# A change to a kernel

A Trainium2 kernel in raw Bass. Each change is traced through the code before it is run; then its result is given, and at the end why.

## The inputs

From the reference program:

~~~python
D_MODEL = 1024
BATCH = 1
SEQ = 512
DEPTH = 1
DEC_BATCH = 8
DEC_SEQ = 4
PAST_LEN = 2048
PAGE_SIZE = 128
D_MIX = D_MODEL
D_HGRN = D_MIX // 2
H_HGRN = 4
DK_HGRN = D_HGRN // H_HGRN
DV_HGRN = D_HGRN // H_HGRN
D_FOX = D_MIX - D_HGRN
H_FOX = 8
DH_FOX = D_FOX // H_FOX
D_FF = 2816
CHUNK_HGRN = 64
Q_BLOCK = 128
EPS = 1e-6
TINY = 1e-30
NEG = -1e30
D_IN = 4 * D_HGRN + 3 * D_FOX + H_FOX
kernel_name = 'hymba_hgrn2_fox_macaron_step'
_drawn_inputs = setup_inputs
def setup_inputs(seed: int = 0) -> dict:
    key = jax.random.key(seed)
    ks = jax.random.split(key, 24)
    n_pages = PAST_LEN // PAGE_SIZE
    n_used = DEC_BATCH * n_pages
    n_pool = n_used + max(1, n_used // 4)
    nrm = jax.random.normal
    f32 = jnp.float32
    page_table = jax.random.permutation(ks[0], n_pool)[:n_used].reshape(DEC_BATCH, n_pages).astype(jnp.int32)
    return {
        'x_prompt': nrm(ks[1], (BATCH, SEQ, D_MODEL), f32),
        'x_sample': nrm(ks[2], (DEC_BATCH, DEC_SEQ, D_MODEL), f32),
        'cache_k': nrm(ks[3], (DEPTH, n_pool, PAGE_SIZE, H_FOX, DH_FOX), f32),
        'cache_v': nrm(ks[4], (DEPTH, n_pool, PAGE_SIZE, H_FOX, DH_FOX), f32),
        'cache_logf': jax.nn.log_sigmoid(3.0 + nrm(ks[5], (DEPTH, n_pool, PAGE_SIZE, H_FOX), f32)),
        'state_hgrn': 0.5 * nrm(ks[6], (DEPTH, DEC_BATCH, H_HGRN, DK_HGRN, DV_HGRN), f32),
        'page_table': page_table,
        'norm_ffn1': 1.0 + 0.02 * nrm(ks[7], (DEPTH, D_MODEL), f32),
        'ffn1_w_in': nrm(ks[8], (DEPTH, D_MODEL, 2 * D_FF), f32) * D_MODEL ** -0.5,
        'ffn1_w_out': nrm(ks[9], (DEPTH, D_FF, D_MODEL), f32) * D_FF ** -0.5,
        'norm_mix': 1.0 + 0.02 * nrm(ks[10], (DEPTH, D_MODEL), f32),
        'w_in_mix': nrm(ks[11], (DEPTH, D_MODEL, D_IN), f32) * D_MODEL ** -0.5,
        'hgrn_lb': nrm(ks[12], (DEPTH, D_HGRN), f32),
        'fox_f_bias': 3.0 + 0.5 * nrm(ks[13], (DEPTH, H_FOX), f32),
        'hgrn_out_gain': 1.0 + 0.02 * nrm(ks[14], (DEPTH, D_HGRN), f32),
        'fox_out_gain': 1.0 + 0.02 * nrm(ks[15], (DEPTH, D_FOX), f32),
        'w_out_mix': nrm(ks[16], (DEPTH, D_MIX, D_MODEL), f32) * D_MIX ** -0.5,
        'norm_ffn2': 1.0 + 0.02 * nrm(ks[17], (DEPTH, D_MODEL), f32),
        'ffn2_w_in': nrm(ks[18], (DEPTH, D_MODEL, 2 * D_FF), f32) * D_MODEL ** -0.5,
        'ffn2_w_out': nrm(ks[19], (DEPTH, D_FF, D_MODEL), f32) * D_FF ** -0.5,
        'norm_final': 1.0 + 0.02 * nrm(ks[20], (D_MODEL,), f32),
    }
def setup_inputs(seed=0):
    import zlib
    import numpy as np
    out = dict(_drawn_inputs(seed))
    spreads = {}
    factors = {'norm_ffn1': 4.959,
     'hgrn_out_gain': 8.0,
     'fox_out_gain': 5.144,
     'norm_ffn2': 8.0,
     'norm_final': 2.963}
    for name, (base, spread) in spreads.items():
        noise = np.random.default_rng([zlib.crc32(name.encode()), seed]).standard_normal(out[name].shape)
        drawn = base * np.exp(spread * noise) if base else spread * noise
        out[name] = __import__('jax').numpy.asarray(drawn.astype(out[name].dtype))
    for name, factor in factors.items():
        out[name] = (out[name] * factor).astype(out[name].dtype)
    return out
~~~

## The kernel

This version passes the check below. Parts that the changes do not touch are left out, as marked.

~~~python
from contextlib import ExitStack
import numpy as np
import concourse.bass as bass
from concourse import mybir
F32 = mybir.dt.float32
F32R = mybir.dt.float32r
I32 = mybir.dt.int32
U8 = mybir.dt.uint8
ACT = mybir.ActivationFunctionType
ALU = mybir.AluOpType
AX_X = mybir.AxisListType.X
ds = bass.ds
P = 128
EPS = 1e-6
TINY = 1e-30
NEG = -1e30
D = 1024
SEQ = 512
DB, DS_ = 8, 4
# ... lines 20 to 22 left out
TT = SEQ // P
# ... lines 24 to 27 left out
H_HG, H_FX, DH = 4, 8, 64
# ... lines 29 to 31 left out
PAGES, PAGE, N_POOL = 16, 128, 160
PAST = PAGES * PAGE
UC = 2 * P
SLOT = max(CHUNKS) * UC
SCALE = DH ** -0.5
assert sum(CHUNKS) == KF and all(c % 2 == 0 for c in CHUNKS) and SEQ % P == 0
def build(nc, io):
    y_prompt, y_sample, k_prompt, v_prompt, lf_prompt, s_prompt, k_sample, v_sample, lf_sample, s_sample = io["outs"]
    ctx = ExitStack()
    with ctx:
        ROW = 4 * T
# ... lines 43 to 48 left out
        def at(name, shape, dt, offset):
            size = int(np.prod(shape[1:])) * (1 if dt == U8 else 4)
            assert offset + size <= END, (name, offset + size, END)
            return nc.alloc_sbuf_tensor_at(name, shape, dt, offset=offset)
        top = [C0]
# ... lines 54 to 81 left out
        SQ_AT = top[0]
# ... lines 83 to 87 left out
        ident = const("ident", [P, P])
# ... lines 89 to 94 left out
        ps = ctx.enter_context(nc.psum_tensor("ps", [P, 8, 512], F32))
        def sem(name):
            return ctx.enter_context(nc.semaphore(name))
# ... lines 98 to 149 left out
        T_Q, T_F, T_I, T_G, T_FQ, T_FK, T_FV = (4 * n for n in range(7))
        LEVELS = tuple(range(7))
        NL = len(LEVELS)
        DIAG = NL
# ... lines 154 to 159 stand in the diff
        hg_gain = const("hg_gain", [P, H_HG])
# ... lines 161 to 165 left out
        page_row = const("page_row", [1, P], I32)
# ... lines 167 to 173 stand in the diff
        iota_done, mask_step = sem("iota_done"), sem("mask_step")
        lb_step = sem("lb_step")
        def mix_tile(base, i, parts=slice(0, P), cols=slice(0, T)):
# ... lines 177 to 254 left out
            def after(self, step, turn=0):
                return turn * len(self.steps) + (self.steps.index(step) + 1)
        SETS, SET_PAGES = 4, 4
        K_RING, V_RING = 3, 6
        HEAD_AT = [2 + 8 * i for i in range(H_HG)]
        FOX_AT = 37
        UNIT_TILES = ((0, 1), (2,), (3,))
        UNITS = H_FX * len(UNIT_TILES)
        TURNS = 76
        KEYS_BY_SCALAR = 36
        AUG_Q, AUG_K, AUG = slice(64, 64 + H_FX), slice(96, 96 + H_FX), 96 + H_FX
        B_KT, B_S, B_O, B_M, B_L, B_C, B_D = 0, 2, 3, 4, 5, 6, 7
        M_NEW, M_CUM, M_LF, M_PT, M_PTN, M_MAX, M_TOP, M_SUM, M_OUT = 0, 0, 64, 0, 256, 0, 0, 0, 0
        NR = DS_ * H_FX
        def unit_at(u):
            return FOX_AT + u + u // 6
# ... lines 271 to 293 left out
        M_AT = [RING + n * 4 * SLOT for n in range(6)]
        G_AT = [a + 4 * KD * UC for a in M_AT]
        class Area:
            def __init__(self, start, size):
                self.top, self.end = start, start + size
            def take(self, name, shape, dt=F32):
                t = at(name, shape, dt, self.top)
                self.top += (int(np.prod(shape[1:])) * 4 + 31) // 32 * 32
                assert self.top <= self.end, (name, self.top - self.end)
                return t
# ... lines 304 to 307 left out
        d_kT = at("d_keysT", [P, 2, 2, SET_PAGES * PAGE], F32, M_AT[3])
        area = Area(M_AT[4], 4 * KD * UC)
        d_sfx = [area.take(f"d_suffix{n}", [P, 4 * PAGE]) for n in range(2)]
        d_p = area.take("d_prob", [P, 4 * PAGE])
        tmp = area.take("mix_tmp", [P, SEQ])
        area = Area(M_AT[5], 4 * KD * UC)
# ... lines 314 to 321 left out
        area = Area(row(0), 8 * ROW)
# ... lines 323 to 331 left out
        area = Area(row(8), 4 * ROW)
        s_S0 = area.take("s_states", [P, H_HG, DB // 2, P])
        s_o = area.take("s_out", [P, P])
        area = Area(row(12), 4 * ROW)
# ... lines 336 to 345 left out
        s_ss, s_ms, s_r, s_t = (const(f"s_norm_{n}", [P, 1]) for n in ("sum", "mean", "root", "step"))
        v_nat = at("v_nat", [P, TT, D_FX], F32, row(8))
        k_st = [at(f"k_staged{n}", [P, D_FX], F32, row(12) + n * 4 * D_FX) for n in range(4)]
        area = Area(row(2 * KD + T_I), 4 * ROW)
        q_aug = [area.take(f"q_aug{j}", [AUG, SEQ]) for j in range(2)]
        k_aug = [area.take(f"k_aug{j}", [AUG, SEQ]) for j in range(2)]
        area = Area(row(2 * KD + T_F), 4 * ROW)
        o_nat = area.take("o_nat", [P, TT, D_FX])
# ... lines 354 to 360 stand in the diff
        fs_q, fs_m, fs_r = (at(f"sample_norm_{n}", [P, NJ, NS], F32, row(2 * KD + T_F) + 4 * P * n) for n in range(3))
        d_lf = at("d_log_f", [P, PAGE * H_FX], F32, T0)
        d_inc = at("d_log_f_sums", [P, H_FX, PAGE], F32, T0 + 4 * PAGE * H_FX)
        d_tot = at("d_page_sums", [P, H_FX], F32, T0 + 8 * PAGE * H_FX)
        d_vn = at("d_new_values", [P, D_FX], F32, SUMSQ_AT)
        d_nb = const("d_new_bias", [NR, DB * (NS + DS_)])
# ... lines 367 to 369 left out
        d_selx = const("d_step_rows", [P, P // H_FX])
# ... lines 371 to 377 stand in the diff
        assert 12 * P + 8 * NR + 4 * NS <= 4 * T
        d_causal = const("d_causal", [NR, DS_])
        d_mx = const("d_max", [P, 4])
# ... lines 381 to 384 left out
        hk_ready, hq_upd, hk_upd, hT_upd, hl_done, hp_done = (sem(f"hg_{n}") for n in (
# ... lines 386 to 392 left out
        s_dve = Steps("s_dve", "f zero k q diag lv0 uq0 t2 lv1 uq1 t4 x0 o0 S00 S01 S02 S03 intra "
                      "x1 o1 sum S10 S11 S12 S13 ms r2 r3 r4 gain fin")
        s_pool = Steps("s_pool", "uk0 uk1 vw00 vw01 dec00 vw02 dec01 vw03 dec02 dec03 "
                       "vw10 vw11 dec10 vw12 dec11 vw13 dec12 dec13")
        s_pe = Steps("s_pe", "v lv0 lv1 kt x0 vn st00 st01 st02 st03 intra x1 st10 st11 st12 st13 y")
# ... lines 398 to 400 left out
        v_stored = sem("v_stored")
# ... lines 402 to 408 stand in the diff
        dc_step = sem("dc_step")
        dvn_zero = sem("dvn_zero")
        lf_landed, lf_scan, tot_done, suf_ready, suf_stored = (sem(n) for n in (
            "lf_landed", "lf_scan", "tot_done", "suf_ready", "suf_stored"))
        dk_landed = [sem(f"dk_landed{n}") for n in range(K_RING)]
# ... lines 414 to 421 stand in the diff
        ls_step, lsB_done, w_step = sem("ls_step"), sem("lsB_done"), sem("w_step")
# ... lines 423 to 439 left out
        def later_pages_tensor(pe):
            pe.wait_ge(lf_scan, H_FX + 1)
            pe.wait_ge(mix_consts, 1)
            pe.matmul(LATER, d_later[:, :], d_tot[:, :], start=True, stop=True, skip_group_check=True).then_inc(tot_done, 1)
# ... lines 444 to 446 left out
        def suffix_vector(dve):
            dve.wait_ge(lf_scan, H_FX + 2)
            nc.vector.tensor_tensor(d_inc[:, :, :], d_tot[:, :].rearrange("p (h o) -> p h o", o=1)
                                    .to_broadcast([P, H_FX, PAGE]), d_inc[:, :, :], ALU.subtract).then_inc(suf_ready, 1)
        def suffix_store(sp):
# ... lines 452 to 458 stand in the diff
                f = mix_tile(T_F, i)
                nc.vector.tensor_scalar(f, f, one_lb[:, i:i + 1], lb[:, i:i + 1], ALU.mult, ALU.add).then_inc(f_ready, 1)
# ... lines 461 to 464 left out
        def page_load(sp, page, cache, dst, landed):
            sp.dma_start(dst, cache[0, ds(page, 1)].rearrange("o s h d -> (o s) (h d)")).then_inc(landed, 16)
        def key_set(sp, n, pages):
            b, s = divmod(n, SETS)
# ... lines 469 to 473 left out
        def value_pair(sp, w, pages):
            b, half, k = VALUE_PAIRS[w]
            dst, landed, _ = value_slot(w)
# ... lines 477 to 483 stand in the diff
                sp.dma_start(s_S0[:, h, :, :], io["state_hgrn"][0, hb * 4:hb * 4 + 4, h].rearrange("b k v -> k b v"))\
                    .then_inc(S0_landed, 16)
        def states_out(sp, hb, h):
            sp.wait_ge(s_dve.sem, s_dve.after(f"S{hb}{h}"))
            sp.dma_start(s_sample[0, hb * 4:hb * 4 + 4, h].rearrange("b k v -> k b v"), s_S0[:, h, :, :])\
                .then_inc(Sn_stored, 16)
        def mix_sync(sp):
# ... lines 491 to 494 left out
            sp.wait_ge(mm_done, 2 * P_MIX_OUT - 1)
# ... lines 496 to 502 stand in the diff
                b, i = divmod(x, 8)
                if x % 2 and x // 2 + K_RING < DB * SETS:
                    sp.wait_ge(kT_done, 2 * x + 2)
# ... lines 506 to 518 left out
                        value_pair(sp, FREED_BY[w], pages)
                if x == 60:
# ... lines 521 to 528 stand in the diff
                        if x == STATE_AT[hb] + 2 + h:
                            states_out(sp, hb, h)
# ... lines 531 to 592 left out
        def heads_tensor(pe, x):
            for i in range(H_HG):
# ... lines 595 to 607 left out
                if n == 8:
                    pe.wait_ge(h_act.sem, h_act.after("kn", i))
                    for c in range(TT):
                        mm = pe.matmul(ps[:, B_C, c * P:(c + 1) * P], h_kn[:, c, :], h_v[:, c, :], start=True, stop=True,
                                       skip_group_check=True)
                    mm.then_inc(h_pe.sem, 1)
                if n == 10:
# ... lines 615 to 617 left out
                    for c in range(TT):
                        o = ps[:, B_C, c * P:(c + 1) * P]
                        mm = pe.matmul(o, h_sc[i % 2][:, c * P:(c + 1) * P], h_v[:, c, :], start=True, stop=(c == 0),
                                       skip_group_check=True)
                        if c:
                            mm = pe.matmul(o, h_Q[i % 2][:, c * P:(c + 1) * P], h_S[:, c - 1, :], start=False, stop=True,
                                           skip_group_check=True)
# ... lines 625 to 713 left out
        def fox_scores_tensor(pe, x):
            for u in range(UNITS):
# ... lines 716 to 727 left out
                c0 = 0
# ... lines 729 to 732 left out
        def fox_tensor(pe, x):
            for u in range(UNITS):
# ... lines 735 to 747 left out
                if x == unit_at(u) + 3:
# ... lines 749 to 755 left out
                    for t in tiles:
                        for s in range(t + 1):
                            mm = pe.matmul(ps[:, B_C, t * DH:(t + 1) * DH], probT[u % 2][:, k * P:(k + 1) * P],
                                           v_nat[:, s, h * DH:(h + 1) * DH], start=(s == 0), stop=(s == t),
                                           skip_group_check=True)
# ... lines 761 to 789 left out
        def rows_tensor(pe, x):
            b, i = divmod(x, 8)
            if x == 3:
                pe.wait_ge(dc_step, 1)
                pe.wait_ge(fx_step, 7)
                pe.matmul(ps[:, B_M, M_CUM:M_CUM + NS], d_e8[:, :], fx_cum[:, SEQ:T], start=True, stop=True,
                          skip_group_check=True)
                for n in range(TT + 1):
                    mm = pe.transpose(ps[0:N_TOK[n], B_M, M_LF + n * H_FX:M_LF + (n + 1) * H_FX],
                                      fx_lf[:, n * P:n * P + N_TOK[n]], ident[0:H_FX, 0:H_FX])
                mm.then_inc(lft_done, 1)
# ... lines 801 to 807 stand in the diff
                for j in range(NJ):
                    mm = pe.matmul(ps[0:NR, B_M, M_NEW:M_NEW + NS], d_q[b % 2][:, j * NR:(j + 1) * NR],
                                   pT[:, T_FK + j, SEQ:T], start=(j == 0), stop=(j == NJ - 1), skip_group_check=True)
                mm.then_inc(new_done, 1)
# ... lines 812 to 825 left out
            if i == 4 and 1 <= b <= DB:
# ... lines 827 to 829 left out
                pe.matmul(ps[:, B_M, M_TOP:M_TOP + 1], d_top[:, :], ones[0:1, 0:1], start=True, stop=True,
                          skip_group_check=True).then_inc(topB_done, 1)
            if i == 5 and 1 <= b <= DB:
                pe.wait_ge(ls_step, 2 * b)
                pe.matmul(ps[:, B_M, M_SUM:M_SUM + 1], d_rows[:, :], d_ls[:, 3:4], start=True, stop=True,
                          skip_group_check=True).then_inc(lsB_done, 1)
# ... lines 836 to 843 left out
        def outputs_tensor(pe, x):
            for c in range(DB):
                if x == OUT_AT[c]:
# ... lines 847 to 851 left out
                    for j in range(NJ):
                        mm = pe.matmul(ps[:, B_M, M_OUT + j * NR:M_OUT + (j + 1) * NR], d_o[:, j * P:(j + 1) * P],
                                       d_w[c % 2][:, :], start=True, stop=True, skip_group_check=True)
                    mm.then_inc(oT_done, 1)
        OUT_AT = [8 * b + 19 for b in range(DB - 1)] + [70]
        def products_tensor(pe, x):
            def scores(y, k):
                n, j = y // 2, 2 * (y % 2) + k
                b, s = divmod(n, SETS)
                half, pp = divmod(s, 2)
                for q in range(2):
# ... lines 863 to 869 stand in the diff
                pe.wait_ge(landed, count)
# ... lines 871 to 885 left out
            if active:
                by_act, by_dve = keys_copied(y)
                pe.wait_ge(kc_act, by_act)
                if by_dve:
                    pe.wait_ge(kc_dve, by_dve)
                b, i = divmod(y, 8)
# ... lines 892 to 896 left out
            for w, (b, half, k) in values_of(x):
# ... lines 898 to 913 stand in the diff
                levels_tensor(pe, x)
# ... lines 915 to 930 left out
        def heads_scalar(act, x):
            for i in range(H_HG):
# ... lines 933 to 955 left out
                if n == 13:
                    act.wait_ge(hn_v, 4 * i + 4)
                    for c in range(TT):
                        nc.scalar.activation(h_kn[:, c, :], ps[:, B_C, c * P:(c + 1) * P], ACT.Copy,
                                             scale=h_r[:, c:c + 1]).then_inc(h_act.sem, 1)
# ... lines 961 to 974 left out
                act.wait_ge(s_dve.sem, s_dve.after("sum"))
# ... lines 976 to 997 left out
        def fox_stage_scalar(act, x):
            for h in range(H_FX):
                if x == (FOX_AT - 2 if h < 2 else unit_at(3 * (h - 2) + 2) + 1):
# ... lines 1001 to 1005 left out
                    nc.scalar.activation(q_aug[j][0:DH, :], pT[j * DH:(j + 1) * DH, T_FQ + h // 2, 0:SEQ], ACT.Copy,
                                         scale=SCALE).then_inc(q_staged, 1)
        def fox_copy_scalar(act, x):
            for u in range(UNITS):
                if x == unit_at(u) + 3:
                    n = sum(t + 1 for t in UNIT_TILES[u % 3]) * P
# ... lines 1012 to 1014 left out
                    nc.scalar.activation(probT[u % 2][:, 0:n], ps[:, B_D, 0:n], ACT.Copy).then_inc(fpt_copied, 1)
            for j in range(NJ):
                if x == NORM_AT[j] + 7 - 2 * (j == NJ - 1):
# ... lines 1018 to 1024 stand in the diff
                    c0 = 0
                    if u >= 2:
                        act.wait_ge(fpt_done, u - 1)
                    for t in UNIT_TILES[r]:
# ... lines 1029 to 1038 stand in the diff
                    act.wait_ge(fo_scaled, 4 * j + 4)
                    if j:
                        act.wait_ge(fn_v, 6 * j - 5)
                    nc.scalar.activation(tmp[:, :].rearrange("p (t d) -> p t d", t=TT), o_nat[:, :, j * P:(j + 1) * P],
                                         ACT.Square).then_inc(fn_sq, 1)
                if n == 2:
                    act.wait_ge(fn_v, 6 * j + 2)
# ... lines 1046 to 1051 stand in the diff
                if b >= 2:
                    act.wait_ge(qk_done, (b - 1) * 16)
                    act.wait_ge(new_done, b - 1)
                for p in range(2):
                    half = slice(p * DH, (p + 1) * DH)
# ... lines 1057 to 1067 stand in the diff
                    act.wait_ge(pt_done[half], b)
                    act.wait_ge(ls_step, 2 * b)
                rows = slice(half * 2 * NR, (half + 1) * 2 * NR)
                nc.scalar.activation(d_p[rows, :], ps[rows, B_S, :], ACT.Exp, bias=d_sm[rows, 1:2],
                                     accum_out=d_ls[rows, 0:1]).then_inc(dexp[half], 1)
                if half == 0:
                    nc.scalar.activation(d_pn[:, :], d_pn[:, :], ACT.Exp, bias=d_sm[0:NR, 1:2],
                                         accum_out=d_ls[0:NR, 1:2]).then_inc(dexp[0], 1)
            def copy_probsT(b, half):
# ... lines 1077 to 1079 left out
                nc.scalar.activation(d_pT[b % 2][:, half, :, :].rearrange("s p r -> s (p r)"),
                                     ps[:, B_M, M_PT:M_PT + 8 * NR], ACT.Copy).then_inc(pt_copied[half], 1)
                if half == 0:
                    nc.scalar.activation(d_pTn[b % 2][0:NS, :], ps[0:NS, B_M, M_PTN:M_PTN + NR], ACT.Copy)\
                        .then_inc(pt_copied[0], 1)
            def copy_out(b, half):
# ... lines 1086 to 1088 left out
                rows = slice((1 - half) * 2 * NR, (2 - half) * 2 * NR)
                nc.scalar.activation(d_o[rows, :], ps[rows, B_O, :], ACT.Copy).then_inc(oc_done[half], 1)
# ... lines 1091 to 1100 stand in the diff
                probabilities(b - 1, 1)
            for c in range(DB):
# ... lines 1103 to 1111 left out
            if i == 4 and 1 <= b <= DB:
                act.wait_ge(dd_step, b)
                nc.scalar.activation(d_sm[:, 3:4], d_sm[:, 2:3], ACT.Exp, scale=-1.0).then_inc(de_done, 1)
        COPY_AT = [(8 * b + 13, 8 * b + 17) for b in range(DB - 1)] + [(67, 69)]
        def forget_scalar(act, x):
            if x == 0:
                act.wait_ge(fx_step, 3)
                nc.scalar.activation(fx_t[:, :], fx_t[:, :], ACT.Exp).then_inc(fx_step, 1)
                act.wait_ge(fx_step, 4)
                nc.scalar.activation(fx_t[:, :], fx_t[:, :], ACT.Ln, bias=1.0).then_inc(fx_step, 1)
        def mix_scalar(act, split_hi):
            act.preload_act_table_set("natural_log_exp_and_others")
            for x in range(TURNS):
# ... lines 1125 to 1130 stand in the diff
                fox_scalar(act, x)
                if 66 <= x < 70:
                    i = x - 66
                    act.wait_ge(hfin, H_HG)
                    if i == 0:
                        act.wait_ge(s_dve.sem, s_dve.after("fin"))
                    nc.scalar.activation(o_hi[:, i, :], pT[:, T_G + i, :], ACT.Copy).then_inc(hh_hi, 1)
                if x == 72:
                    act.wait_ge(kT_done, 4 * DB * SETS)
                    act.wait_ge(qk_done, 4 * DB * SETS)
# ... lines 1141 to 1148 left out
        def forget_vector(dve, x):
# ... lines 1150 to 1156 left out
            if x == 1:
# ... lines 1158 to 1162 left out
                nc.vector.tensor_tensor_scan(fx_cum[:, :], fx_reset[:, :], fx_lf[:, :], 0.0, ALU.mult,
                                             ALU.add).then_inc(fx_step, 1)
        def rows_vector(dve, x):
            if x == 2:
                nc.vector.tensor_copy(d_e8[:, :].rearrange("k (a h) -> k a h", h=H_FX),
                                      ident[0:H_FX, 0:H_FX].rearrange("k (o h) -> k o h", o=1)
                                      .to_broadcast([H_FX, P // H_FX, H_FX])).then_inc(dc_step, 1)
                nc.vector.tensor_reduce(d_selx[:, :], ident[:, :].rearrange("p (a h) -> p a h", h=H_FX), AX_X, ALU.add)\
                    .then_inc(dc_step, 1)
# ... lines 1172 to 1189 stand in the diff
                nc.vector.tensor_copy(lf_nat[:, 0:TT, :], ps[:, B_M, M_LF:M_LF + TT * H_FX]
# ... lines 1191 to 1197 stand in the diff
                                        ALU.mult).then_inc(dc_step, 1)
# ... lines 1199 to 1205 stand in the diff
                n = x - HEAD_AT[i]
                K, Q = h_K[i % 2], h_Q[i % 2]
                if n == -1:
                    dve.wait_ge(hl_done, 8 * i + 1)
                    dve.wait_ge(sc_zero, 2)
                    if i:
                        dve.wait_ge(hp_done, 8 * i)
                    nc.vector.memset(settled[:, DIAG:DIAG + 1], 0.0)
                    nc.vector.copy_predicated(h_sc[i % 2][:, :], hg_mask[:, DIAG, :], ps[:, B_L, :]).then_inc(hp_done, 1)
# ... lines 1215 to 1265 left out
        def states_vector(dve, x):
# ... lines 1267 to 1342 left out
            if x == 28:
                went("gain", "y")
                three = s_F[:, :].rearrange("p (h t) -> p h t", h=H_HG)
                nc.vector.tensor_tensor(three, ps[:, B_D, 0:P].rearrange("p (h t) -> p h t", h=H_HG),
                                        hg_gain[:, :].rearrange("p (h o) -> p h o", o=1).to_broadcast([P, H_HG, NS]),
                                        ALU.mult).then_inc(s_dve.sem, 1)
                own("gain")
                g = pT[:, T_G:T_G + H_HG, SEQ:T]
                nc.vector.tensor_tensor(g, g, three, ALU.mult).then_inc(s_dve.sem, 1)
        def fox_stage_vector(dve, x):
            for h in range(H_FX):
                if x == (FOX_AT - 2 if h < 2 else unit_at(3 * (h - 2) + 2) + 1):
# ... lines 1355 to 1357 left out
                    else:
# ... lines 1359 to 1364 stand in the diff
                    dve.wait_ge(fs_exp, TT * h + TT)
                    nc.vector.reciprocal(fx_inv[:, :], fx_sum[:, h % 2, :]).then_inc(fo_scaled, 1)
                    dve.wait_ge(fo_scaled, 2 * h + 1)
                    dve.wait_ge(fpv_done, 3 * h + 3)
                    nc.vector.tensor_tensor(o_nat[:, :, h * DH:(h + 1) * DH],
# ... lines 1370 to 1391 stand in the diff
                    dve.wait_ge(fn_sq, j + 1)
                    nc.vector.tensor_reduce(fn_ss[:, :, :].rearrange("p t a -> p (t a)"),
                                            tmp[:, :].rearrange("p (a d) -> p a d", d=DH), AX_X, ALU.add).then_inc(fn_v, 1)
                    dve.wait_ge(fn_v, 6 * j + 1)
                    nc.vector.tensor_scalar(fn_ms[:, :, :], fn_ss[:, :, :], 1.0 / DH, EPS, ALU.mult, ALU.add)\
# ... lines 1397 to 1412 left out
        def fox_lo_vector(dve, x):
            for j in range(NJ):
                if x == NORM_AT[j] + 7 - 2 * (j == NJ - 1):
# ... lines 1416 to 1418 left out
                        dve.wait_ge(k_stored[1], 16 * 2)
# ... lines 1420 to 1440 stand in the diff
                    .then_inc(mx_step, 1)
            if i == 5 and b < DB:
# ... lines 1443 to 1452 stand in the diff
                    dve.wait_ge(pt_done[0], b)
                nc.vector.tensor_tensor(d_pn[:, :], ps[0:NR, B_M, M_NEW:M_NEW + NS], d_nb[:, b * NS:(b + 1) * NS],
                                        ALU.add).then_inc(sn_done, 1)
                dve.wait_ge(sn_done, b + 1)
                nc.vector.tensor_reduce(d_mx[0:NR, 1:2], d_pn[:, :], AX_X, ALU.max).then_inc(snm_done, 1)
            if i == 3 and 1 <= b <= DB:
                dve.wait_ge(mxT_done, b)
                nc.vector.tensor_reduce(d_top[:, 0:NR], ps[0:1, B_M, M_MAX:M_MAX + P].rearrange("o (g r) -> o r g", r=NR),
                                        AX_X, ALU.max).then_inc(top_step, 1)
# ... lines 1462 to 1491 left out
        def sums_vector(dve, x):
            b, i = divmod(x, 8)
            if i == 4 and 1 <= b <= DB:
# ... lines 1495 to 1498 left out
                nc.vector.tensor_tensor(d_ls[:, 2:3], d_ls[:, 0:1], d_ls[:, 1:2], ALU.add).then_inc(ls_step, 1)
# ... lines 1500 to 1502 left out
        def mix_vector(dve, split_lo):
# ... lines 1504 to 1507 left out
                nc.vector.memset(h_sc[n][:, :], 0.0).then_inc(sc_zero, 1)
# ... lines 1509 to 1514 stand in the diff
                heads_vector(dve, x)
# ... lines 1516 to 1519 left out
                if 69 <= x < 73:
                    i = x - 69
                    dve.wait_ge(hh_hi, i + 1)
                    dve.wait_ge(fpv_done, UNITS)
                    dve.wait_ge(v_stored, 16 * (TT + 1))
# ... lines 1525 to 1531 stand in the diff
            dve.wait_ge(oF_done, 2 * DB)
            o = oF[:, T_FV:T_FV + NJ, SEQ:T]
            flat_m = fs_m[:, :, :].rearrange("p j t -> p (j t)")
            gain = fx_gain[:, :].rearrange("p (j o) -> p j o", o=1).to_broadcast([P, NJ, NS])
            nc.vector.tensor_tensor(fs_q[:, :, :], o, o, ALU.mult).then_inc(fs_v, 1)
            dve.wait_ge(fs_ss, 1)
            nc.vector.tensor_scalar(flat_m, ps[:, B_L, 0:NJ * NS], 1.0 / DH, EPS, ALU.mult, ALU.add).then_inc(fs_v, 1)
# ... lines 1539 to 1589 left out
                pool.wait_ge(s_pe.sem, s_pe.after("lv1"))
# ... lines 1591 to 1612 left out
        def mix_gpsimd(pool):
            pool.wait_ge(ff_done, 1)
            nc.gpsimd.memset(d_vn[:, :], 0.0).then_inc(dvn_zero, 1)
            for x in range(TURNS):
                levels_gpsimd(pool, x)
                states_gpsimd(pool, x)
                if x == FOX_AT - 5:
# ... lines 1620 to 1624 left out
                    for j in range(2):
# ... lines 1626 to 1635 stand in the diff
        @block.sync
# ... lines 1637 to 1904 left out
        def _(dve):
# ... lines 1906 to 2029 left out
            with dve.Fori(1, MIX_PAIRS - 1) as i:
# ... lines 2031 to 2037 stand in the diff
            dve.wait_ge(ff_done, 1)
            nc.vector.tensor_tensor(halves(ffT[:, :]), ps[0:H_FX, 2:4, 0:HALF], rstd[0:H_FX, :, :],
# ... lines 2040 to 2054 left out
        def _(pool):
# ... lines 2056 to 2060 left out
            def squares(stage, x_wait):
                for d in range(KD):
# ... lines 2063 to 2071 left out
                    add = nc.gpsimd.tensor_tensor(sumsq[:, :], sumsq[:, :], sq[:, :], ALU.add)
# ... lines 2073 to 2097 left out
~~~

## The check

Each version is built for the chip and then run in the instruction-level simulator with its race detector on. The run must end, and the outputs must be finite and agree with the reference within bounds. A version can fail by a data race, a semaphore race, a deadlock, NaN or inf, wrong values, a read of memory that it has not written, or a refusal by the build. The simulator fills memory that was never written with NaN and refuses most reads of bytes that still belong to an earlier tile. The race detector takes semaphore waits and drains, with what follows from them, as order. Queue order serves between TensorE's matmuls and transposes, except in the row-tile case below; on another engine it does not order a compute instruction's write after an earlier compute instruction's read, whatever the distance. It also counts as data races, when nothing orders them, two engines on one PSUM bank and 32-partition quadrant, reads included; two matmuls from different row tiles of one tiling mode into one bank and quadrant; and two Pool instructions in which different Q7 cores both read or both write the same 16 partitions, the cores being counted from each operand's start partition. A wait on an engine's compute instruction covers its earlier compute instructions. Most reads of SBUF or PSUM bytes last written under another tensor's name are refused, padding included.

## Change 1, to the kernel above

~~~diff
--- before.py
+++ after.py
@@ -154,6 +154,7 @@
         NJ = D_FX // P
         neg_mask = const("neg_mask", [P, P])
         fx_reset = const("fx_reset", [H_FX, T])
+        MASK_AT = top[0]
         hg_mask = const("hg_mask", [P, DIAG + 1, SEQ], U8)
         f_bias = const("f_bias", [H_FX, 1])
         hg_lb = const("hg_lb", [P, H_HG])
@@ -167,7 +168,7 @@
         settled = const("settled", [P, NL + 4])
         bmask = const("bmask", [NS, DB])
         bmask4 = const("bmask_heads", [P, DB])
-        suf_d = nc.dram_tensor("suffix_scratch", (DB * 2, 2, H_FX, 4, PAGE), F32, kind="Internal").ap()
+        suf_d = nc.dram_tensor("suffix_scratch", (DB * 2, 2, DS_, H_FX, 4, PAGE), F32, kind="Internal").ap()
         gates_done = sem("gates_done")
         const_done = sem("const_done")
         mix_consts = sem("mix_consts")
@@ -354,7 +355,8 @@
         area = Area(row(2 * KD + T_Q), 4 * ROW)
         prob = [area.take(f"prob{j}", [P, SEQ]) for j in range(2)]
         probT = [area.take(f"probT{j}", [P, SEQ]) for j in range(2)]
-        fx_max, fx_nmax, fx_sum = (area.take(f"fx_{n}", [P, 2, TT]) for n in ("max", "neg_max", "sum"))
+        fx_nmax, fx_sum = (area.take(f"fx_{n}", [P, 2, TT]) for n in ("neg_max", "sum"))
+        fx_mask = at("fx_mask", [P, SEQ], F32, MASK_AT)
         fx_inv = area.take("fx_inv", [P, TT])
         fn_ss, fn_ms, fn_r, fn_t = (area.take(f"fx_norm_{n}", [P, TT, 2]) for n in ("sum", "mean", "root", "step"))
         oF = pT
@@ -371,7 +373,6 @@
         d_sel = const("d_step_mask", [P, DS_])
         d_row = const("d_same_row", [P, NR])
         d_rows = at("d_same_rows", [P, P], F32, SQ_AT)
-        d_bias = at("d_bias_rows", [P, P], F32, SQ_AT + 4 * P)
         d_top = at("d_top", [1, P], F32, SQ_AT + 8 * P)
         d_w = [at(f"d_weights{n}", [P, NR], F32, SQ_AT + 12 * P + 4 * NR * n) for n in range(2)]
         d_cqx = at("d_cum_pick", [P, DB, DS_], F32, SQ_AT + 12 * P + 8 * NR)
@@ -402,7 +403,8 @@
         aug_const = sem("aug_const")
         q_staged, k_staged = sem("q_staged"), sem("k_staged_s")
         head_rows = sem("head_rows")
-        fs_done, fs_masked, fs_max, fs_exp = (sem(n) for n in ("fs_done", "fs_masked", "fs_max", "fs_exp"))
+        mask_wide = sem("mask_wide")
+        fs_done, fs_max, fs_exp = (sem(n) for n in ("fs_done", "fs_max", "fs_exp"))
         fpt_done, fpt_copied, fpv_done, fo_scaled = (sem(n) for n in ("fpt_done", "fpt_copied", "fpv_done", "fo_scaled"))
         fn_sq, fn_v, fn_a, fn_T, fn_hi, fn_lo = (sem(n) for n in ("fn_sq", "fn_v", "fn_a", "fn_T", "fn_hi", "fn_lo"))
         hh_hi, hh_lo = sem("hg_out_hi"), sem("hg_out_lo")
@@ -414,8 +416,8 @@
         dv_landed = [sem(f"dv_landed{n}") for n in range(V_RING)]
         sfx_landed = [sem(f"sfx_landed{n}") for n in range(2)]
         d_zero, dq_done = sem("d_zero"), sem("dq_done")
-        kT_done, kc_act, kc_dve, qk_done, sb_done, new_done = (sem(n) for n in (
-            "kT_done", "kc_act", "kc_dve", "qk_done", "sb_done", "new_done"))
+        kT_done, kc_act, kc_dve, qk_done, new_done = (sem(n) for n in (
+            "kT_done", "kc_act", "kc_dve", "qk_done", "new_done"))
         sn_done, snm_done, mx_step, mxT_done, top_step, topB_done, dd_step, de_done = (sem(n) for n in (
             "sn_done", "snm_done", "mx_step", "mxT_done", "top_step", "topB_done", "dd_step", "de_done"))
         dexp = [sem("dexp_a"), sem("dexp_b")]
@@ -452,7 +454,8 @@
             sp.wait_ge(suf_ready, 1)
             for r in range(8):
                 page, quad = 2 * (r // 4) + r % 2, r % 4 // 2
-                sp.dma_start(suf_d[:, quad, :, page, :], d_inc[r:P:8, :, :]).then_inc(suf_stored, 16)
+                for t in range(DS_):
+                    sp.dma_start(suf_d[:, quad, t, :, page, :], d_inc[r:P:8, :, :]).then_inc(suf_stored, 16)
         def gates_vector(dve):
             dve.wait_ge(gates_done, 2 * H_HG)
             for i in range(H_HG):
@@ -477,7 +480,7 @@
             for q in range(2):
                 page_load(sp, pages[b][8 * half + 4 * (k // 2) + 2 * q + k % 2], io["cache_v"], dst[:, q, :], landed)
         def suffix_load(sp, b):
-            sp.dma_start(d_sfx[b % 2][0:NR, :], suf_d[2 * b:2 * b + 2].rearrange("a q h p s -> (a q h) (p s)"))\
+            sp.dma_start(d_sfx[b % 2][:, :], suf_d[2 * b:2 * b + 2].rearrange("a q t h p s -> (a q t h) (p s)"))\
                 .then_inc(sfx_landed[b % 2], 16)
         def states_in(sp, hb):
             for h in range(H_HG):
@@ -496,7 +499,7 @@
             key_set(sp, 2, pages)
             sp.wait_ge(ff_done, 1)
             states_in(sp, 0)
-            sp.wait_ge(suf_stored, 16 * 8)
+            sp.wait_ge(suf_stored, 16 * 8 * DS_)
             for b in range(2):
                 suffix_load(sp, b)
             for x in range(TURNS):
@@ -521,8 +524,8 @@
                     sp.wait_ge(kT_done, 4 * (LATE_SET + 1))
                     for w in LATE_PAIRS:
                         value_pair(sp, w, pages)
-                if i == 1 and 2 <= b + 1 < DB:
-                    sp.wait_ge(sb_done, 2 * b)
+                if i == 3 and 2 <= b + 1 < DB:
+                    sp.wait_ge(mx_step, 8 * b - 3)
                     suffix_load(sp, b + 1)
                 for hb in range(2):
                     for h in range(H_HG):
@@ -801,7 +804,7 @@
             if x == 4 or (i == 1 and 1 <= b < DB):
                 pe.wait_ge(dq_done, 2 * b + 2)
                 if b == 0:
-                    pe.wait_ge(dc_step, 13)
+                    pe.wait_ge(dc_step, 8)
                     pe.wait_ge(lf_copied, 1)
                 else:
                     pe.wait_ge(pt_copied[0], 2 * b)
@@ -863,7 +866,7 @@
                     g = 2 * half + q
                     mm = pe.matmul(ps[g * NR:(g + 1) * NR, B_S, pp * 2 * PAGE:(pp + 1) * 2 * PAGE],
                                    d_q[b % 2][:, j * NR:(j + 1) * NR], d_kT[:, y % 2, k, q * 2 * PAGE:(q + 1) * 2 * PAGE],
-                                   start=(j == 0), stop=False, skip_group_check=True)
+                                   start=(j == 0), stop=(j == NJ - 1), skip_group_check=True)
                 mm.then_inc(qk_done, 1)
             def values(w, b, half, k):
                 src, landed, count = value_slot(w)
@@ -898,16 +901,6 @@
                 values(w, b, half, k)
             if active:
                 scores(y, 1)
-                b, i = divmod(y, 8)
-                if i % 4 == 3:
-                    half = i // 4
-                    if half == 0:
-                        pe.wait_ge(sfx_landed[b % 2], 16 * (b // 2 + 1))
-                    if b == 0:
-                        pe.wait_ge(dc_step, 12)
-                    rows = slice(half * 2 * NR, (half + 1) * 2 * NR)
-                    pe.matmul(ps[rows, B_S, :], d_bias[0:NR, rows], d_sfx[b % 2][0:NR, :], start=False, stop=True,
-                              skip_group_check=True).then_inc(sb_done, 1)
         def mix_tensor(pe):
             pe.wait_ge(drained, 2 * P_MIX_OUT)
             for x in range(TURNS):
@@ -1018,7 +1011,7 @@
                     act.wait_ge(fn_T, j + 1)
                     nc.scalar.activation(o_hi[:, H_HG + j, 0:SEQ], ps[:, B_D, :], ACT.Copy, scale=fx_gain[:, j:j + 1])\
                         .then_inc(fn_hi, 1)
-        def fox_scalar(act, x):
+        def fox_exp_scalar(act, x):
             for u in range(UNITS):
                 if x == unit_at(u) + 1:
                     h, r = divmod(u, 3)
@@ -1029,10 +1022,11 @@
                         act.wait_ge(fs_max, TT * h + UNIT_TILES[r][-1] + 1)
                         if r == 0 and h >= 2:
                             act.wait_ge(fo_scaled, 2 * (h - 2) + 1)
-                        nc.scalar.activation(prob[u % 2][:, c0:c0 + (t + 1) * P], ps[:, B_L, c0:c0 + (t + 1) * P], ACT.Exp,
+                        nc.scalar.activation(prob[u % 2][:, c0:c0 + (t + 1) * P], ps[:, B_L, c0:c0 + (t + 1) * P], ACT.Exp, scale=-1.0,
                                              bias=fx_nmax[:, h % 2, t:t + 1], accum_out=fx_sum[:, h % 2, t:t + 1])\
                             .then_inc(fs_exp, 1)
                         c0 += (t + 1) * P
+        def fox_scalar(act, x):
             for j in range(NJ):
                 n = x - NORM_AT[j]
                 if n == 0:
@@ -1046,6 +1040,13 @@
                     nc.scalar.activation(fn_r[:, :, :], fn_ms[:, :, :], ACT.Ln).then_inc(fn_a, 1)
                     act.wait_ge(fn_a, 2 * j + 1)
                     nc.scalar.activation(fn_r[:, :, :], fn_r[:, :, :], ACT.Exp, scale=-0.5).then_inc(fn_a, 1)
+        def keys_scalar(act, x):
+            if x < 2 * DB * SETS:
+                for k in range(2 if x < KEYS_BY_SCALAR else 1):
+                    act.wait_ge(kT_done, 2 * x + k + 1)
+                    if x >= 2:
+                        act.wait_ge(qk_done, 2 * (x - 1))
+                    nc.scalar.activation(d_kT[:, x % 2, k, :], ps[:, B_KT + k, :], ACT.Copy).then_inc(kc_act, 1)
         def decode_scalar(act, x):
             b, i = divmod(x, 8)
             def query(b):
@@ -1057,11 +1058,6 @@
                     dst = d_q[b % 2][half, :].rearrange("k (j c) -> k j c", j=NJ)[:, :, p:p + NR:H_FX]
                     nc.scalar.activation(dst, pT[half, T_FQ:T_FQ + NJ, SEQ + b * DS_:SEQ + (b + 1) * DS_], ACT.Copy,
                                          scale=SCALE).then_inc(dq_done, 1)
-            def copy_key(k):
-                act.wait_ge(kT_done, 2 * x + k + 1)
-                if x >= 2:
-                    act.wait_ge(qk_done, 2 * (x - 1))
-                nc.scalar.activation(d_kT[:, x % 2, k, :], ps[:, B_KT + k, :], ACT.Copy).then_inc(kc_act, 1)
             def probabilities(b, half):
                 act.wait_ge(mx_step, 8 * b + 4 * half + 4)
                 if b:
@@ -1091,10 +1087,6 @@
             if x == 0:
                 act.wait_ge(d_zero, 4)
                 query(0)
-            if x < 2 * DB * SETS:
-                copy_key(0)
-                if x < KEYS_BY_SCALAR:
-                    copy_key(1)
             if i == 5 and b < DB:
                 probabilities(b, 0)
             if i == 1 and 1 <= b <= DB:
@@ -1125,6 +1117,8 @@
                 heads_scalar(act, x)
                 states_scalar(act, x)
                 fox_copy_scalar(act, x)
+                keys_scalar(act, x)
+                fox_exp_scalar(act, x)
                 decode_scalar(act, x)
                 forget_scalar(act, x)
                 fox_stage_scalar(act, x)
@@ -1172,18 +1166,14 @@
                 nc.vector.tensor_reduce(d_row[:, :], ident[:, :].rearrange("p (g r) -> p r g", r=NR), AX_X, ALU.add)\
                     .then_inc(dc_step, 1)
                 nc.vector.memset(d_nb[:, :], NEG).then_inc(dc_step, 1)
-                nc.vector.memset(d_bias[:, :], 0.0).then_inc(dc_step, 1)
                 nc.vector.memset(d_mx[:, :], NEG).then_inc(dc_step, 1)
                 nc.vector.memset(d_ls[:, :], 0.0)
-                dve.wait_ge(dc_step, 6)
+                dve.wait_ge(dc_step, 5)
                 nc.vector.tensor_reduce(d_sel[:, :], d_selx[:, :].rearrange("p (g t) -> p t g", t=DS_), AX_X, ALU.add)\
                     .then_inc(dc_step, 1)
                 nc.vector.tensor_copy(d_rows[:, :].rearrange("p (g r) -> p g r", r=NR),
                                       d_row[:, :].rearrange("p (o r) -> p o r", o=1).to_broadcast([P, 4, NR]))\
                     .then_inc(dc_step, 1)
-                for t in range(DS_):
-                    nc.vector.tensor_copy(d_bias[0:NR, :].rearrange("p (g t h) -> p t g h", t=DS_, h=H_FX)[:, t, :, :],
-                                          ident[0:NR, 0:NR].rearrange("p (g h) -> p g h", h=H_FX)).then_inc(dc_step, 1)
             if x == 3:
                 dve.wait_ge(lft_done, 1)
                 nc.vector.tensor_copy(d_cum[:, :], ps[:, B_M, M_CUM:M_CUM + NS]).then_inc(dc_step, 1)
@@ -1191,7 +1181,7 @@
                                       .rearrange("p (i h) -> p i h", h=H_FX))
                 nc.vector.tensor_copy(lf_nat[0:NS, TT, :], ps[0:NS, B_M, M_LF + TT * H_FX:M_LF + (TT + 1) * H_FX])\
                     .then_inc(lf_copied, 1)
-                dve.wait_ge(dc_step, 13)
+                dve.wait_ge(dc_step, 8)
                 def each(t, n):
                     return t[0:n, :].rearrange("p (o s) -> p o s", o=1).to_broadcast([n, DB, DS_])
                 nc.vector.tensor_tensor(d_cqx[:, :, :], d_cum[:, :].rearrange("p (b s) -> p b s", s=DS_), each(d_sel, P),
@@ -1199,7 +1189,7 @@
                 nc.vector.tensor_tensor(d_nb[:, :].rearrange("p (b c) -> p b c", b=DB)[:, :, 0:DS_], each(d_causal, NR),
                                         d_cum[0:NR, :].rearrange("p (b s) -> p b s", s=DS_),
                                         ALU.subtract).then_inc(dc_step, 1)
-                dve.wait_ge(dc_step, 15)
+                dve.wait_ge(dc_step, 10)
                 nc.vector.tensor_reduce(d_cq[:, :], d_cqx[:, :, :], AX_X, ALU.add).then_inc(dc_step, 1)
         def levels_vector(dve, x):
             for i in range(H_HG):
@@ -1359,6 +1349,19 @@
                         dve.wait_ge(fs_done, 4 * (h - 1))
                     nc.vector.tensor_copy(k_aug[j][0:DH, :], pT[j * DH:(j + 1) * DH, T_FK + h // 2, 0:SEQ])\
                         .then_inc(k_staged, 1)
+        def fox_max_vector(dve, x):
+            for u in range(UNITS):
+                if x == unit_at(u) + 1:
+                    h, r = divmod(u, 3)
+                    c0 = 0
+                    for t in UNIT_TILES[r]:
+                        c1 = c0 + (t + 1) * P
+                        dve.wait_ge(fs_done, TT * h + UNIT_TILES[r][-1] + 1)
+                        if u == 0:
+                            dve.wait_ge(mask_wide, 2)
+                        nc.vector.tensor_tensor_reduce(ps[:, B_L, c0:c1], ps[:, B_L, c0:c1], fx_mask[:, SEQ - (c1 - c0):SEQ], -1.0,
+                                                       -NEG, ALU.add, ALU.min, fx_nmax[:, h % 2, t:t + 1]).then_inc(fs_max, 1)
+                        c0 = c1
         def fox_vector(dve, x):
             for h in range(H_FX):
                 if x == unit_at(3 * h + 2) + 4:
@@ -1370,22 +1373,6 @@
                                             ps[:, B_C, 0:TT * DH].rearrange("p (t d) -> p t d", d=DH),
                                             fx_inv[:, :].rearrange("p (t o) -> p t o", o=1).to_broadcast([P, TT, DH]),
                                             ALU.mult).then_inc(fo_scaled, 1)
-            for u in range(UNITS):
-                if x == unit_at(u) + 1:
-                    h, r = divmod(u, 3)
-                    c0 = 0
-                    for t in UNIT_TILES[r]:
-                        c1 = c0 + (t + 1) * P
-                        dve.wait_ge(fs_done, TT * h + UNIT_TILES[r][-1] + 1)
-                        tile = ps[:, B_L, c1 - P:c1]
-                        nc.vector.tensor_tensor(tile, tile, neg_mask[:, :], ALU.add).then_inc(fs_masked, 1)
-                        dve.wait_ge(fs_masked, h * (2 * TT) + (2 * t + 1))
-                        nc.vector.tensor_reduce(fx_max[:, h % 2, t:t + 1], ps[:, B_L, c0:c1], AX_X, ALU.max)\
-                            .then_inc(fs_masked, 1)
-                        dve.wait_ge(fs_masked, h * (2 * TT) + (2 * t + 2))
-                        nc.vector.tensor_scalar(fx_nmax[:, h % 2, t:t + 1], fx_max[:, h % 2, t:t + 1], -1.0, None,
-                                                ALU.mult).then_inc(fs_max, 1)
-                        c0 = c1
             for j in range(NJ):
                 n = x - NORM_AT[j]
                 if n == 1:
@@ -1420,21 +1407,24 @@
                     nc.vector.scalar_tensor_tensor(o_lo[:, H_HG + j, 0:SEQ], ps[:, B_D, :], fx_gain[:, j:j + 1],
                                                    o_hi[:, H_HG + j, 0:SEQ].bitcast(F32), ALU.mult, ALU.subtract)\
                         .then_inc(fn_lo, 1)
-        def decode_vector(dve, x):
+        def maxima_vector(dve, x):
             b, i = divmod(x, 8)
             def row_max(b, half):
                 rows = slice(half * 2 * NR, (half + 1) * 2 * NR)
                 own = 8 * b + 4 * half
-                dve.wait_ge(sb_done, 2 * b + half + 1)
+                dve.wait_ge(qk_done, 16 * b + 8 * half + 8)
+                if half == 0:
+                    dve.wait_ge(sfx_landed[b % 2], 16 * (b // 2 + 1))
                 if b:
                     dve.wait_ge(mxT_done, b)
-                nc.vector.tensor_reduce(d_mx[rows, 0:1], ps[rows, B_S, :], AX_X, ALU.max).then_inc(mx_step, 1)
+                nc.vector.tensor_tensor_reduce(ps[rows, B_S, :], ps[rows, B_S, :], d_sfx[b % 2][rows, :], 1.0, NEG, ALU.add,
+                                               ALU.max, d_mx[rows, 0:1]).then_inc(mx_step, 1)
                 dve.wait_ge(mx_step, own + 1)
                 dve.wait_ge(snm_done, b + 1)
                 nc.vector.tensor_tensor(d_mx[rows, 2:3], d_mx[rows, 0:1], d_mx[rows, 1:2], ALU.max).then_inc(mx_step, 1)
                 dve.wait_ge(mx_step, own + 2)
                 if b == 0:
-                    dve.wait_ge(dc_step, 16)
+                    dve.wait_ge(dc_step, 11)
                 nc.vector.tensor_tensor(d_sm[rows, 0:1], d_mx[rows, 2:3], d_cq[rows, b:b + 1], ALU.add).then_inc(mx_step, 1)
                 dve.wait_ge(mx_step, own + 3)
                 nc.vector.tensor_tensor(d_sm[rows, 1:2], d_cq[rows, b:b + 1], d_sm[rows, 0:1], ALU.subtract)\
@@ -1443,10 +1433,13 @@
                 row_max(b, 0)
             if i == 1 and 1 <= b <= DB:
                 row_max(b - 1, 1)
+        def keys_vector(dve, x):
             if KEYS_BY_SCALAR <= x < 2 * DB * SETS:
                 dve.wait_ge(kT_done, 2 * x + 2)
                 dve.wait_ge(qk_done, 2 * (x - 1))
                 nc.vector.tensor_copy(d_kT[:, x % 2, 1, :], ps[:, B_KT + 1, :]).then_inc(kc_dve, 1)
+        def decode_vector(dve, x):
+            b, i = divmod(x, 8)
             if x == 4 or (i == 1 and 1 <= b < DB):
                 dve.wait_ge(new_done, b + 1)
                 if b:
@@ -1509,6 +1502,9 @@
             for x in range(TURNS):
                 forget_vector(dve, x)
                 levels_vector(dve, x)
+                maxima_vector(dve, x)
+                fox_max_vector(dve, x)
+                keys_vector(dve, x)
                 fox_vector(dve, x)
                 states_vector(dve, x)
                 decode_vector(dve, x)
@@ -1525,7 +1521,6 @@
                     nc.vector.tensor_tensor(o_lo[:, i, :], pT[:, T_G + i, :], o_hi[:, i, :].bitcast(F32), ALU.subtract)\
                         .then_inc(hh_lo, 1)
                 if x == 73:
-                    dve.wait_ge(sb_done, 2 * DB)
                     dve.wait_ge(pt_done[1], DB)
                     dve.wait_ge(fn_sq, NJ)
                     split_lo(P_MIX_OUT, 0, KD)
@@ -1626,10 +1621,17 @@
                         nc.gpsimd.tensor_copy(q_aug[j][AUG_Q, :], fx_cum[:, 0:SEQ]).then_inc(aug_const, 1)
                         nc.gpsimd.tensor_scalar(k_aug[j][AUG_K, :], fx_cum[:, 0:SEQ], -1.0, None, ALU.mult)\
                             .then_inc(aug_const, 1)
+                if x == FOX_AT - 3:
+                    pool.wait_ge(hp_done, 8 * H_HG)
+                    pool.wait_ge(s_dve.sem, s_dve.after("lv1"))
+                    pool.wait_ge(head_rows, 4)
+                    nc.gpsimd.memset(fx_mask[:, 0:SEQ - P], 0.0).then_inc(mask_wide, 1)
+                    nc.gpsimd.tensor_copy(fx_mask[:, SEQ - P:SEQ], neg_mask[:, :]).then_inc(mask_wide, 1)
                 for h in range(H_FX):
                     if x == (FOX_AT - 4 if h < 2 else unit_at(3 * (h - 2) + 2) + 1):
                         if h >= 2:
                             pool.wait_ge(fs_done, 4 * (h - 1))
+                            pool.wait_ge(mask_wide, 2)
                         picked = ident[0:H_FX, h:h + 1].to_broadcast([H_FX, SEQ])
                         nc.gpsimd.tensor_copy(k_aug[h % 2][AUG_Q, :], picked).then_inc(head_rows, 1)
                         nc.gpsimd.tensor_copy(q_aug[h % 2][AUG_K, :], picked).then_inc(head_rows, 1)
@@ -2031,7 +2033,7 @@
                 for j in range(2):
                     project_out(i + P_MIX_IN, j, i * 4 + 2 * j)
                     split_lo(i + (P_MIX_IN + 1), j, KD)
-            dve.wait_ge(suf_stored, 16 * 8)
+            dve.wait_ge(suf_stored, 16 * 8 * DS_)
             project_out(P_MIX_OUT - 1, 0, MIX_TILES - 4)
             gates_vector(dve)
             project_out(P_MIX_OUT - 1, 1, MIX_TILES - 2)
~~~

### Trace

1. Hunks in order.
 - `MASK_AT` records the start of `hg_mask`; `suf_d` gains a `DS_` axis.
 - `fx_max` goes, and `fx_mask` [P, 512] F32 is placed at `MASK_AT`. `d_bias` goes.
 - Semaphores: `mask_wide` in, `fs_masked` and `sb_done` out.
 - `suffix_store` issues 32 DMAs. `suffix_load` fills 128 rows of `d_sfx`, at i == 3 behind `mx_step`. The `suf_stored` waits become 16*8*DS_.
 - PE: `dc_step` 13 becomes 8, `stop` is set at j == 3, and the bias matmul into B_S goes.
 - ACT: exp gets scale -1.0; keys and exp move earlier in the turn.
 - DVE: `dc_step` is renumbered, and `tensor_tensor_reduce` is used in B_L and B_S. Order is now maxima, fox max, keys, fox, states, decode. The x == 73 `sb_done` wait goes.
 - Pool: builds `fx_mask` at x = 34, with a wait before later head rows.

2. Size of the alias. `hg_mask` is (DIAG + 1) * 512 = 8 * 512 = 4096 bytes. `fx_mask` takes 512 * 4 = 2048 bytes from the same start, so it covers levels 0 to 3 and spills into no later constant. `fx_reset`, just before it, is 2176 bytes per partition for T = 544, a multiple of 32, so alignment leaves no offset.

3. Can `fx_mask` overwrite live masks? Head readers are `copy_predicated` steps. Head i starts after `hp_done` 8*i, which gives eight increments a head (diagonal plus seven levels) and 32 in all. Pool waits `hp_done, 8 * H_HG` = 32. The sample path has `diag lv0 lv1`, and Pool waits for `lv1`. The bodies of the level steps are not printed, but four steps per sequence need two levels. Closed by those two waits.

4. Pool core ownership. Head rows write from start partition 64 or 96 with core 0, while the full-height memset writes 64..79 with core 4. These are different cores on one 16-partition group. At x = 33 heads 0 and 1 give `head_rows` 4, and Pool waits for 4 at x = 34; that also covers the `aug_const` writes at x = 32. The next head rows are h = 2 at unit_at(2)+1 = 40, behind `pool.wait_ge(mask_wide, 2)`. The Trainium skill's GPSIMD reference asks for exactly such a completion wait between cores. Both directions have one.

5. Who writes `fx_mask` before DVE reads it? The memset covers 0:384 and the copy covers 384:512, two increments. DVE waits `mask_wide, 2` at u == 0 (x = 38). The writer of `neg_mask` is unseen; Pool has waited on `ff_done` and DVE's `hp_done` by then.

6. Mask slices. Tile 0: width 128, slice 384:512, only the triangle. Tile 1: c0 = 128, c1 = 384, slice 256:512, zeros then triangle. Tile 3: slice 0:512. The triangle falls on the last 128 columns each time, as `c1 - P:c1` did.

7. Sign arithmetic. The output is -(s + m), and min from -NEG = 1e30 gives -(max), which is what `fx_nmax` held. ACT computes exp(-1 * (-(s + m)) - max), the old value. Masked entries become exp(about -1e30) = 0. The operands are one PSUM tensor, one SBUF tensor and a 4-byte PSUM output. The PSUM page allows one PSUM tensor input, so this is legal. The argument order matches the decode use (1.0, NEG, add, max).

8. B_L between engines. ACT waits `fs_max` TT*h + last tile + 1: 2, 3, 4 for h = 0. For unit 0 that means both reductions finished before the first exp reads, so there is no bank overlap. There is one `fs_max` increment per tile, as before.

9. `dc_step` recount: e8 1, selx 2, row 3, nb 4, mx 5; wait 5; sel 6, rows 7; at x = 3 cum 8; wait 8; cqx 9, nb 10; wait 10; cq 11. PE's 8 at x = 4 includes the `d_cum` copy out of M_CUM, which the M_NEW matmul overwrites. `row_max` waits 11 for `d_cq`. Every printed count agrees.

10. Suffix layout. B_S row is g*32 + r. The removed bias put rows in order g, t, h, and the new load is `(a q t h)` = 2*2*4*8 = 128 with g = 2a + q. The store slice `suf_d[:, quad, t, :, page, :]` is [16, 8, 128], equal to `d_inc[r:P:8]`. 8*4 DMAs at 16 give 512, and both waits ask for 512. Rows 32..127 of `d_sfx` are now all written.

11. `d_sfx` reuse. At b = 1, SP waits `mx_step` 5. `row_max(0, 1)` has own = 4, and its first instruction, the last reader of slot 0, makes 5. At b = 6 the wait is 45, and `row_max(5, 1)` has own = 44. Load b+1 goes to slot (b-1)%2, the same slot. DVE issues this at x = 8b+1 and SP waits at 8b+3, with no dependence on that load. The landing counts 16*(b//2+1) hold: slot 0 gets loads 0, 2, 4, 6.

12. B_S completion. Each `scores` gives one `qk_done`. After y = 8b+3 the count is 16b+8, and after y = 8b+7 it is 16b+16; `row_max` asks for those. Does the second column pair's `start` damage the first? It clears bits over the whole bank and quadrant, but the first pair has finished all four j and nothing accumulates later. With the bias matmul gone this is harmless. Half 0 is quadrants 0 and 1, half 1 is 2 and 3, so PE and DVE may work side by side. PE's wait before reusing rows is among lines left out; it had to cover ACT's exp read already, and that follows `mx_step`, hence the DVE write.

13. Waits removed at x == 73. `sb_done` guarded PE reads of `d_sfx` and `d_bias`. Now DVE reads `d_sfx`, and each `row_max` waits on its own `mx_step` own + 1, so the read is finished. `pt_done[1], DB` follows the last exp and every score.

14. Deadlock from reordering. `row_max(b, 0)` at 8b+5 needs `snm_done` b+1, made at x = 4 or 8b+1. DVE keys still precede PE's next-turn products. ACT exp now comes before staging and decode in its turn. It needs `fs_max` (DVE, after maxima) and `fo_scaled` for h-2, issued at unit_at(3h-4)+4, at most unit_at(3h), one turn earlier. Head staging for h is at unit_at(3h-4)+1, also well before its scores. No printed cycle appears.

15. `fx_nmax` rewrite at head h+2: DVE first waits `fs_done` of that head. PE's guard on B_L is unprinted, yet it must follow ACT's read of B_L by the same exp that reads `fx_nmax`.

16. Weighing. No fault was found. The riskiest new access is `fx_mask` over `hg_mask`, closed by `pool.wait_ge(hp_done, 8 * H_HG)` with the `lv1` wait and by `dve.wait_ge(mask_wide, 2)`. Next is the `d_sfx` reload, closed by `mx_step, 8 * b - 3`. The residual risk is in unseen readers of `hg_mask` and in the reduce instruction's exact form. The forecast is that the version passes.

Verdict before the run: it passes the check (chance of passing: 82 in 100).

### Result

The version passed the check. It also gave the right result on a Trainium2 chip.

## Why change 1 passed

A near version failed with a data race:

~~~text
RaceCondition: Serialization hazard (Pool instruction with Q7 core 0 writing SBUF partitions 64-79 then Pool instruction with Q7 core 4 writing SBUF partitions 64-79): the earlier instruction is Pool instruction #102 and engine Pool is only synchronized with Pool instructions through #95 when the current instruction issues; two Q7 cores both reading, or both writing, the same 16 SBUF partitions at the same time can corrupt data and hang the Pool engine (seen on trn2 hardware). Make the Pool engine wait for the earlier instruction's completion before it issues the current one.
Earlier instruction:
[cut]
~~~

From that version to this one:

~~~diff
--- before.py
+++ after.py
@@ -1625,4 +1625,5 @@
                     pool.wait_ge(hp_done, 8 * H_HG)
                     pool.wait_ge(s_dve.sem, s_dve.after("lv1"))
+                    pool.wait_ge(head_rows, 4)
                     nc.gpsimd.memset(fx_mask[:, 0:SEQ - P], 0.0).then_inc(mask_wide, 1)
                     nc.gpsimd.tensor_copy(fx_mask[:, SEQ - P:SEQ], neg_mask[:, :]).then_inc(mask_wide, 1)
@@ -1631,4 +1632,5 @@
                         if h >= 2:
                             pool.wait_ge(fs_done, 4 * (h - 1))
+                            pool.wait_ge(mask_wide, 2)
                         picked = ident[0:H_FX, h:h + 1].to_broadcast([H_FX, SEQ])
                         nc.gpsimd.tensor_copy(k_aug[h % 2][AUG_Q, :], picked).then_inc(head_rows, 1)
~~~

The most delicate place is the Pool engine at x = 34. The head rows of x = 33, such as `k_aug[h % 2][AUG_Q, :]`, start at partition 64, so core 0 writes partitions 64 to 71. The new `nc.gpsimd.memset(fx_mask[:, 0:SEQ - P], 0.0)` starts at partition 0, so core 4 writes 64 to 79. The byte ranges differ, but the checker forbids two cores writing one 16-partition group with nothing between them. That rule is in the check and the message, and queue order does not satisfy it.

The near version lacked `pool.wait_ge(head_rows, 4)`. Its message names core 0, then core 4, on partitions 64-79. The pair is likely a head-row copy (#102) and the mask memset, since Pool was synchronized only through #95. Heads 0 and 1 give two increments each, so 4 covers all those copies and the earlier `aug_const` writes.

The second added line, `pool.wait_ge(mask_wide, 2)`, orders the opposite direction: core 4 first, then core 0 for head 2 at x = 40. That line missing alone was not run.

Overlaying `hg_mask` is kept right by `pool.wait_ge(hp_done, 8 * H_HG)` and the `lv1` wait, as far as the readers are printed. DVE's first mask read waits for `mask_wide` 2.

The trace in hindsight. The forecast was right. Step 4 decided it: it found the cores and both waits before the near version was shown. One clause of it is false: the GPSIMD reference "asks for exactly such a completion wait between cores". That page asks for it when an instruction reads what another core wrote; the rule for two writes is in the check and the message.

The recounts hold: `hp_done` 32, `head_rows` 4, `dc_step` 5, 8, 10 and 11, `suf_stored` 512, and `mx_step` 5 and 45. The result settles the open doubts on the form of `tensor_tensor_reduce` and on unseen readers of `hg_mask`. Steps 3, 12 and 15 rested partly on left-out lines: the level steps, and PE's guards on B_S and B_L.

To carry over. When a full-height Pool write is added beside Pool writes that start at partition 64 or 96, count the Q7 cores from each operand's start and check for a completion wait before and after it, even where the bytes are disjoint.
